# A change to a kernel

A Trainium2 kernel in Tile. Each change is traced through the code before it is run; then its result is given, and at the end why.

## The inputs

From the reference program:

~~~python
D_MODEL = 2048
BATCH = 1
SEQ = 256
DEPTH = 1
N_SUB = 3
D_FF = 5632
POOL_WINDOWS = (2, 4, 8, 16)
POOL_GROUPS = len(POOL_WINDOWS)
POOL_GROUP_W = D_MODEL // 8
POOL_W = POOL_GROUPS * POOL_GROUP_W
HEAD_DIM = 64
N_HEADS = 16
N_KV_HEADS = 2
GQA_GROUP = N_HEADS // N_KV_HEADS
WINDOW = 128
BLK = 128
NUM_BUCKETS = 32
MAX_EXACT = NUM_BUCKETS // 2
REL_MAX_DIST = 128
EPS = 1e-6
NEG_INF = -1e30
IN_SPLITS = (POOL_W, N_HEADS * HEAD_DIM, N_KV_HEADS * HEAD_DIM, N_KV_HEADS * HEAD_DIM, D_MODEL, D_MODEL)
IN_W = sum(IN_SPLITS)
kernel_name = "hybrid_pool_swa_gated_macaron_block"
_drawn_inputs = setup_inputs
def setup_inputs(seed: int = 0) -> dict:
    key = jax.random.key(seed)
    ks = jax.random.split(key, 24)
    L = DEPTH
    def dense(k, shape, fan_in):
        return jax.random.normal(k, shape, jnp.float32) * (fan_in ** -0.5)
    def gain(k, shape, s=0.05):
        return 1.0 + s * jax.random.normal(k, shape, jnp.float32)
    return {
        "x": jax.random.normal(ks[0], (BATCH, SEQ, D_MODEL), jnp.float32),
        "c": jax.random.normal(ks[1], (BATCH, D_MODEL), jnp.float32),
        "w_ada": dense(ks[2], (L, D_MODEL, 3 * N_SUB * D_MODEL), D_MODEL),
        "b_ada": 0.02 * jax.random.normal(ks[3], (L, 3 * N_SUB * D_MODEL), jnp.float32),
        "g_ffn1": gain(ks[4], (L, D_MODEL)),
        "w_ffn1_gu": dense(ks[5], (L, D_MODEL, 2 * D_FF), D_MODEL),
        "w_ffn1_down": dense(ks[6], (L, D_FF, D_MODEL), D_FF),
        "g_mix": gain(ks[7], (L, D_MODEL)),
        "w_in": dense(ks[8], (L, D_MODEL, IN_W), D_MODEL),
        "pool_mix": dense(ks[9], (L, POOL_GROUPS, POOL_GROUP_W, POOL_GROUP_W), POOL_GROUP_W),
        "pool_scale": gain(ks[10], (L, POOL_W), 0.1),
        "w_pool_up": dense(ks[11], (L, POOL_W, D_MODEL), POOL_W),
        "q_gain": gain(ks[12], (L, HEAD_DIM)),
        "k_gain": gain(ks[13], (L, HEAD_DIM)),
        "sinks": jax.random.normal(ks[14], (L, N_HEADS), jnp.float32),
        "rel_bias": 0.5 * jax.random.normal(ks[15], (NUM_BUCKETS, N_HEADS), jnp.float32),
        "w_attn_up": dense(ks[16], (L, N_HEADS * HEAD_DIM, D_MODEL), N_HEADS * HEAD_DIM),
        "w_o": dense(ks[17], (L, D_MODEL, D_MODEL), D_MODEL),
        "g_ffn2": gain(ks[18], (L, D_MODEL)),
        "w_ffn2_gu": dense(ks[19], (L, D_MODEL, 2 * D_FF), D_MODEL),
        "w_ffn2_down": dense(ks[20], (L, D_FF, D_MODEL), D_FF),
    }
def setup_inputs(seed=0):
    import zlib
    import numpy as np
    out = dict(_drawn_inputs(seed))
    spreads = {}
    factors = {'g_ffn1': 2.735,
     'g_mix': 3.112,
     'q_gain': 8.0,
     'k_gain': 8.0,
     'sinks': 21.376,
     'g_ffn2': 3.079}
    for name, (base, spread) in spreads.items():
        noise = np.random.default_rng([zlib.crc32(name.encode()), seed]).standard_normal(out[name].shape)
        drawn = base * np.exp(spread * noise) if base else spread * noise
        out[name] = __import__('jax').numpy.asarray(drawn.astype(out[name].dtype))
    for name, factor in factors.items():
        out[name] = (out[name] * factor).astype(out[name].dtype)
    return out
~~~

## The kernel

This version passes the check below. Parts that the changes do not touch are left out, as marked.

~~~python
from contextlib import ExitStack
import concourse.bass as bass
import concourse.tile as tile
from concourse import mybir
from concourse._compat import with_exitstack
from concourse.masks import make_identity
F32 = mybir.dt.float32
F32R = mybir.dt.float32r
BF16 = mybir.dt.bfloat16
AF = mybir.ActivationFunctionType
ALU = mybir.AluOpType
AX = mybir.AxisListType
P = 128
D = 2048
S = 256
T = S // P
DFF = 5632
KD = D // P
KF = DFF // P
NH, NKV, HD = 16, 2, 64
POOL_WINDOWS = (2, 4, 8, 16)
PW = 1024
GW = 256
EPS = 1e-6
NEG = -1e30
CW = 512
# ... lines 27 to 37 stand in the diff
                pool_mix, pool_scale, w_pool_up, q_gain, k_gain, sinks, rel_bias, w_attn_up,
                w_o, g_ffn2, w_ffn2_gu, w_ffn2_down, pool_w, onehot, out):
    nc = tc.nc
    pool = lambda name, bufs=1, **kw: ctx.enter_context(tc.tile_pool(name=name, bufs=bufs, **kw))
    const = pool("const")
    sb = pool("sb")
    ps = pool("ps", space=bass.MemoryType.PSUM)
    dram = pool("dram", space=bass.MemoryType.DRAM)
    uid = [0]
    def nm(s):
        uid[0] += 1
        return f"{s}_{uid[0]}"
    def t_(shape, tag, bufs=1, dt=F32):
        return sb.tile(list(shape), dt, tag=tag, bufs=bufs, name=nm(tag))
    cur, rr = [0], [0]
    def bank_at(i, shape):
        return ps.tile(list(shape), F32, tag=f"bank{i}", name=nm("bank"))
    def bank(shape=(P, CW)):
        rr[0] = (rr[0] + 1) % 4
        return bank_at((1 - cur[0]) * 4 + rr[0], shape)
    ident = const.tile([P, P], F32, name="ident")
    make_identity(nc, ident)
    ones_f = const.tile([P, P], F32, name="ones_f")
# ... lines 61 to 73 stand in the diff
        w = a.shape[1]
        hi = t_([P, w], "t2", T2, F32R)
        lo = t_([P, w], "t2", T2, F32R)
        nc.scalar.copy(hi, a)
        nc.vector.tensor_tensor(lo, a, hi.bitcast(F32), ALU.subtract)
# ... lines 79 to 85 stand in the diff
        m = mcol[:, j, k:k + n]
        nc.vector.tensor_reduce(m, d, AX.X, ALU.add)
        i, o = j // 3, j % 3
        bc = bcol[:, (2 * i + o) * KD + k:(2 * i + o) * KD + k + n]
        if o == 0:
            nc.vector.tensor_tensor(m, m, bc, ALU.add)
        else:
            nc.vector.scalar_tensor_tensor(out=m, in0=m, scalar=1.0, in1=bc, op0=ALU.add, op1=ALU.add)
            nc.vector.tensor_tensor(m, m, gcol[:, i * KD + k:i * KD + k + n], ALU.mult)
    def ada_item(j, c0, i, a):
        if i == 0:
            a.append(t_([P, SW], "acc", 2))
            if j % 3 == 2:
                nc.gpsimd.memset(a[0], 0.0)
                nc.sync.dma_start(a[0][0:1, :], b_ada[0:1, j * D + c0:j * D + c0 + SW])
        raw = t_([P, 2, SW], "raw", RAW)
        nc.sync.dma_start(raw, ada_v[:, 2 * i:2 * i + 2, j * D + c0:j * D + c0 + SW])
        for k in range(2):
            sc = cs[:, 2 * i + k:2 * i + k + 1]
            if i == k == 0 and j % 3 != 2:
                nc.vector.tensor_scalar_mul(a[0], raw[:, k, :], sc)
            else:
                nc.vector.scalar_tensor_tensor(out=a[0], in0=raw[:, k, :], scalar=sc, in1=a[0],
                                               op0=ALU.mult, op1=ALU.add)
        if i < 7:
# ... lines 111 to 130 stand in the diff
    class Set:
        def __init__(self, w, nk, cols, stat, flip=True):
            self.w, self.nk, self.stat = w, nk, stat
            c0, cw = self.cols = cols
            self.chunks = [(o, min(CW, cw - o)) for o in range(0, cw, CW)]
            if flip:
                cur[0] = 1 - cur[0]
            self.banks = [[bank_at(cur[0] * 4 + 2 * t + i, (P, w)) for i, (_, w) in enumerate(self.chunks)]
                          for t in range(T)]
        def load(self, k0, n):
            c0, cw = self.cols
# ... lines 142 to 148 stand in the diff
                wh, wl = wx[:, 0, :], wx[:, 1, :]
            else:
# ... lines 151 to 157 stand in the diff
            first, last = k == k0, k == (self.nk if k1 is None else k1) - 1
            sl = slice(t * P, (t + 1) * P)
            ch = [(i, slice(*self.chunks[i])) for i in range(len(self.chunks))]
            ch = [(i, slice(o.start, o.start + o.stop)) for i, o in ch if chunks is None or i in chunks]
            for i, o in ch:
                nc.tensor.matmul(self.banks[t][i], hi[:, sl], wh[:, o], start=first, stop=False)
            for i, o in ch:
                nc.tensor.matmul(self.banks[t][i], lo[:, sl], wh[:, o], start=False, stop=False)
            for i, o in ch:
                nc.tensor.matmul(self.banks[t][i], hi[:, sl], wl[:, o], start=False, stop=last)
        def step(self, k, raw_k, k0=0, k1=None):
            item = self.prep(k, raw_k)
            for t in range(T):
                self.mm(item, t, None, k0, k1)
    def run(s, hooks=None, k0=0, k1=None):
        grp = min(2 * SW // s.cols[1], 4)
        k1 = s.nk if k1 is None else k1
        for ka in range(k0, k1, grp):
            n = min(grp, k1 - ka)
            raw = s.load(ka, n)
            for k in range(n):
                s.step(ka + k, raw[:, k, :])
                if hooks and (ka + k) in hooks:
                    hooks[ka + k]()
            sidec[0] += sidec[1]
            while side and sidec[0] >= 1:
                sidec[0] -= 1
                side.pop(0)()
        return s.banks
    def pair_T(src, f0, dst_fn):
        b = bank()
        for f in range(2):
            for t in range(T):
                nc.tensor.transpose(b[:, (2 * f + t) * P:(2 * f + t + 1) * P], src(t, f0 + f), ident)
        dst_fn(f0, b)
    ssq = const.tile([P, T, 5], F32, name="ssq")
    nc.gpsimd.memset(ssq, 2 * EPS)
    st = const.tile([P, 8, T], F32, name="st")
    def sumsq(t, n):
        junk = t_([P, CW], "junk", 1, BF16)
        nc.scalar.activation(junk, x_sb[:, t, n * CW:(n + 1) * CW], AF.Square, scale=(D / 2) ** -0.5,
                             accum_out=ssq[:, t, n:n + 1])
    def rsqrt2(v2, s0, r0, a):
        nc.scalar.activation(s0, v2, AF.Sqrt, scale=0.5)
        nc.vector.reciprocal(r0, s0)
        if v2.shape[1] == 1:
            nc.vector.scalar_tensor_tensor(out=a, in0=v2, scalar=r0, in1=r0, op0=ALU.mult, op1=ALU.mult)
        else:
            nc.vector.tensor_tensor(a, r0, r0, ALU.mult)
            nc.vector.tensor_tensor(a, a, v2, ALU.mult)
        nc.vector.tensor_scalar(a, a, -0.25, 1.5, ALU.mult, ALU.add)
    def rstd(t):
        v2, s0, r0, a = (st[:, i, t:t + 1] for i in range(4))
        nc.vector.tensor_reduce(v2, ssq[:, t, :], AX.X, ALU.add)
        rsqrt2(v2, s0, r0, a)
    def scaled(n, t):
        xn = t_([P, CW], "t2", T2)
        nc.vector.tensor_scalar(xn, x_sb[:, t, n * CW:(n + 1) * CW], st[:, 2, t:t + 1], st[:, 3, t:t + 1],
                                ALU.mult, ALU.mult)
        return xn
    def h_T(xn):
        b = bank()
# ... lines 220 to 228 stand in the diff
            if fine:
                nc.vector.tensor_scalar(h[:, f, :], src, g_, b_, ALU.mult, ALU.add)
                nc.scalar.copy(hh[d(k, 1)], h[:, f:f + 1, :])
                nc.vector.tensor_tensor(hl[d(k, 1)], h[:, f:f + 1, :], hh[d(k, 1)].bitcast(F32), ALU.subtract)
            else:
                nc.scalar.activation(h[:, f, :], src, AF.Identity, scale=g_, bias=b_)
        if not fine:
            e = d(4 * n, 4)
            nc.scalar.copy(hh[e], h)
            nc.vector.tensor_tensor(hl[e], h, hh[e].bitcast(F32), ALU.subtract)
    def h_tok(n, t, jb, hh, hl):
# ... lines 240 to 261 stand in the diff
                cs_ = slice(c0 + i * CW, c0 + (i + 1) * CW)
                y = t_([P, CW], "t2", T2)
                nc.vector.tensor_tensor(y, banks[t][i], gates[jgate][:, cs_], ALU.mult)
                nc.vector.tensor_tensor(x_sb[:, t, cs_], x_sb[:, t, cs_], y, ALU.add)
                after(t, (c0 + i * CW) // CW)
    def sqrt_table():
        nc.scalar.activation(st[:, 6, 0:1], ssq[:, 1, 1:2], AF.Sqrt)
    def tail(s, c0, jgate, after):
        items = []
# ... lines 271 to 284 stand in the diff
        tl = tail(s, c0, jgate, sumsq)
# ... lines 286 to 292 stand in the diff
        n = nxt(lambda k: (hh[:, k, :], hl[:, k, :]))
        items = []
# ... lines 295 to 310 stand in the diff
        run(n, {5: ht(2), 9: ht(3)}, TAIL)
        return n.banks, hh, hl
    def store_T(src, f0, n, actT):
        def dst(f, b):
            k = f0 // P + f
            nc.scalar.copy(actT[:, k:k + 2, :].rearrange("p a b -> p (a b)"), b)
        return [lambda f=f: pair_T(lambda t, f: src[:, t, f * P:(f + 1) * P], f, dst) for f in range(0, n // P, 2)]
    def silu_to(sg, g):
        for t in range(T):
            for i in range(len(g[0])):
                nc.scalar.activation(sg[:, t, i * CW:(i + 1) * CW], g[t][i], AF.Silu)
    def times(sg, u):
        for t in range(T):
            for i in range(len(u[0])):
                a = sg[:, t, i * CW:(i + 1) * CW]
                nc.vector.tensor_tensor(a, u[t][i], a, ALU.mult)
    def hook(fs):
        return {3: lambda: [f() for f in fs]} if fs else None
    def ffn(w_gu, w_down, hh, hl, actT, f0, pend, sg, g, jgate, after):
        stat = lambda k: (hh[:, k, :], hl[:, k, :])
        while f0 < DFF:
            fw = min(SW, DFF - f0)
            if sg is None:
                if g is None:
                    g = run(Set(w_gu, KD, (f0, fw), stat), hook(pend))
                    pend = []
                sg = t_([P, T, fw], "sg", 1)
                silu_to(sg, g)
                g = None
            times(sg, run(Set(w_gu, KD, (DFF + f0, fw), stat), hook(pend)))
# ... lines 341 to 385 stand in the diff
    bcol = const.tile([P, KB], F32, name="bcol")
    grow = t_([KG, P], "t2", T2)
    for i, g in enumerate((g_ffn1, g_mix, g_ffn2, pool_scale)):
        n = g.shape[1] // P
        nc.sync.dma_start(grow[i * KD:i * KD + n, :], g[0].rearrange("(k p) -> k p", p=P))
    brow = t_([KB, P], "t2", T2)
    for i in range(3):
        nc.sync.dma_start(brow[2 * KD * i:2 * KD * (i + 1), :],
                          b_ada[0, 3 * i * D:(3 * i + 2) * D].rearrange("(k p) -> k p", p=P))
    for col, row in ((gcol, grow), (bcol, brow)):
        n = row.shape[0]
        b = bank((P, n))
        nc.tensor.transpose(b, row, ident[:n, :n])
        nc.vector.tensor_copy(col, b)
    psc = gcol[:, 3 * KD:]
    for t in range(T):
# ... lines 402 to 407 stand in the diff
    part = [actT[:, a:a + 8, :].rearrange("p a b -> p (a b)").rearrange("p (t n) -> p t n", t=T)
# ... lines 409 to 428 stand in the diff
                        h_tok(n + 1, t, 0, hh, hl)
            for t in range(T):
                for c_ in range(2):
                    a = part[i][:, t, c_ * CW:(c_ + 1) * CW]
                    b = s.banks[t][c_]
                    if n == 0:
                        nc.scalar.copy(a, b)
                    else:
                        nc.vector.tensor_tensor(a, b, a, ALU.add)
                    if n == 3 and i % 2 == 0:
                        nc.scalar.activation(a, a, AF.Silu)
                    if n == 3 and i % 2 == 1:
# ... lines 441 to 447 stand in the diff
    rel = const.tile([NB + 1, NH], F32, name="rel")
    nc.gpsimd.memset(rel[NB:NB + 1, :], NEG)
    nc.sync.dma_start(rel[0:NB, :], rel_bias)
    oh = t_([NB + 1, TOE], "t2", T2)
    nc.sync.dma_start(oh, onehot)
    toe = dram.tile([NH, TOE], F32, name="toe")
    def toeplitz():
        bt = bank((P, TOE))
        nc.tensor.matmul(bt[:NH, :], rel, oh, start=True, stop=True)
        rt = t_([NH, TOE], "t2", T2)
        nc.vector.tensor_copy(rt, bt[:NH, :])
        nc.sync.dma_start(toe, rt)
    toeplitz()
    sink = const.tile([P, NH], F32, name="sink")
    nc.sync.dma_start(sink, sinks[0:1, :].to_broadcast([P, NH]))
    gq = const.tile([P, 2], F32, name="gq")
    for hf in range(2):
        nc.sync.dma_start(gq[hf * HD:(hf + 1) * HD, 0:1], q_gain[0].rearrange("(p o) -> p o", o=1))
        nc.sync.dma_start(gq[hf * HD:(hf + 1) * HD, 1:2], k_gain[0].rearrange("(p o) -> p o", o=1))
    nc.vector.tensor_scalar_mul(gq[:, 0:1], gq[:, 0:1], HD ** -0.5)
    flip = const.tile([P, P], F32, name="flip")
    nc.gpsimd.memset(flip, 0.0)
    nc.gpsimd.affine_select(out=flip, in_=flip, compare_op=ALU.not_equal, fill=1.0, base=-(P - 1),
                            pattern=[[1, P]], channel_multiplier=1)
    def carve(o, *shape):
        n = 1
        for s_ in shape:
            n *= s_
        assert o + n <= KF * S
        a = big[:, o:o + n]
        if len(shape) == 2:
            return a.rearrange("p (a b) -> p a b", b=shape[1])
        return a.rearrange("p (a b c) -> p a b c", b=shape[1], c=shape[2])
    def evac(banks, dst):
        for t in range(T):
            for i, b in enumerate(banks[t]):
                w = b.shape[1]
                nc.scalar.copy(dst[:, t, i * CW:i * CW + w], b)
    b, hh, hl = transition(s, SW, 2, 3, lambda stat: Set(WI, KD, (QO, PW), stat, flip=False))
    big = t_([P, KF * S], "big", 1)
    q_sb = carve(0, T, PW)
    mixT = carve(0, 8, S)
    attnT = carve(2048, 8, S)
    u_sb = carve(4096, T, PW)
    kv_sb = carve(6144, T, 256)
    qT = carve(6656, 8, S)
    kT = carve(8704, NKV, S)
    vR = carve(9216, T, P)
    lg = carve(9472, 4, TOE)
    poolw = carve(9472, 4, TOE)
# ... lines 498 to 504 stand in the diff
    qs = const.tile([P, 6, T, NQK], F32, name="qs")
    def qk_norm():
        for t in range(T):
            for o, src, h0, nh in ((0, q_sb, 0, 8), (CW, q_sb, 8, 8), (0, kv_sb, NH, NKV)):
                w = nh * HD
                sq = t_([P, w], "t2", T2)
                nc.vector.tensor_tensor(sq, src[:, t, o:o + w], src[:, t, o:o + w], ALU.mult)
                nc.vector.tensor_reduce(qs[:, 0, t, h0:h0 + nh], sq.rearrange("p (h d) -> p h d", d=HD), AX.X, ALU.add)
        nc.vector.tensor_scalar(qs[:, 1], qs[:, 0], 2.0 / HD, 2 * EPS, ALU.mult, ALU.add)
        rsqrt2(qs[:, 1], qs[:, 2], qs[:, 3], qs[:, 4])
        nc.vector.tensor_tensor(qs[:, 5], qs[:, 3], qs[:, 4], ALU.mult)
        for t in range(T):
            q3 = q_sb[:, t, :].rearrange("p (h d) -> p h d", d=HD)
            nc.vector.tensor_tensor(q3, q3, qs[:, 5, t, 0:NH].unsqueeze(2).to_broadcast([P, NH, HD]), ALU.mult)
            k3 = kv_sb[:, t, 0:P].rearrange("p (h d) -> p h d", d=HD)
            nc.vector.tensor_tensor(k3, k3, qs[:, 5, t, NH:NQK].unsqueeze(2).to_broadcast([P, NKV, HD]), ALU.mult)
        for a in range(0, 8, 2):
            def dst(f0, b):
                nc.scalar.activation(qT[:, f0:f0 + 2, :].rearrange("p a b -> p (a b)"), b, AF.Copy, scale=gq[:, 0:1])
            pair_T(lambda t, f: q_sb[:, t, f * P:(f + 1) * P], a, dst)
        b = bank()
# ... lines 526 to 532 stand in the diff
        nc.scalar.activation(kT.rearrange("p a b -> p (a b)"), b, AF.Copy, scale=gq[:, 1:2])
        b = bank((P, S))
        for t in range(T):
            nc.tensor.matmul(b[:, t * P:(t + 1) * P], flip, kv_sb[:, t, P:2 * P], start=True, stop=True)
        nc.scalar.copy(vR.rearrange("p a b -> p (a b)"), b)
    HB = 4
# ... lines 539 to 555 stand in the diff
            nc.vector.tensor_tensor(m[:, blk, :], m[:, blk, :], sink[:, h0:h0 + HB], ALU.max)
            nc.vector.tensor_tensor(es[:, blk, :], sink[:, h0:h0 + HB], m[:, blk, :], ALU.subtract)
        nc.vector.tensor_scalar_mul(ng, m, -1.0)
        nc.scalar.activation(es, es, AF.Exp)
        for i in range(HB):
            for blk, (a, e) in enumerate(((0, S), (S, TOE))):
                nc.scalar.activation(l[:, i, a:e], l[:, i, a:e], AF.Exp, bias=ng[:, blk, i:i + 1],
                                     accum_out=sm[:, blk, i:i + 1])
        nc.vector.tensor_tensor(dn, sm, es, ALU.add)
        nc.vector.reciprocal(rc, dn)
        for i in range(HB):
            for blk, (a, e) in enumerate(((0, S), (S, TOE))):
                nc.vector.tensor_scalar_mul(l[:, i, a:e], l[:, i, a:e], rc[:, blk, i:i + 1])
    def heads_out(h0):
        l, kv = lg, h0 // 8
        pT = t_([P, 3, HB, P], "sg", 1)
        for i in range(HB):
            b = bank((P, TOE))
            for g in range(3):
                nc.tensor.transpose(b[:, g * P:(g + 1) * P], l[:, i, g * P:(g + 1) * P], ident)
            nc.scalar.copy(pT[:, :, i, :], b.rearrange("p (g q) -> p g q", g=3))
        b1 = bank((P, 2, P))
        b0 = bank((P, 2, P))
        for hf in range(2):
            r = slice(hf * HD, (hf + 1) * HD)
            vs = slice(kv * HD, (kv + 1) * HD)
            nc.tensor.matmul(b1[r], vR[:, 1, vs], pT[:, 0, hf::2, :], start=True, stop=False)
            nc.tensor.matmul(b1[r], vR[:, 0, vs], pT[:, 1, hf::2, :], start=False, stop=True)
            nc.tensor.matmul(b0[r], vR[:, 0, vs], pT[:, 2, hf::2, :], start=True, stop=True)
        a = h0 // 2
        nc.vector.tensor_copy(attnT[:, a:a + 2, P:2 * P], b1)
        nc.vector.tensor_copy(attnT[:, a:a + 2, 0:P], b0)
    def pooling():
        pT_ = t_([P, 8, S], "sg", 1)
        for a in range(0, 8, 2):
            b = bank((P, 2, S))
            g = a // 2
            for f in range(2):
                lhs = lambda t: u_sb[:, t, (a + f) * P:(a + f + 1) * P]
                nc.tensor.matmul(b[:, f, :], lhs(0), poolw[:, g, 0:S], start=True, stop=False)
                nc.tensor.matmul(b[:, f, P:S], lhs(1), poolw[:, g, S:TOE], start=False, stop=True)
            nc.vector.tensor_copy(pT_[:, a:a + 2, :], b)
        pm = t_([P, 8, GW], "raw", RAW)
        nc.sync.dma_start(pm, pool_mix[0].rearrange("g (k p) d -> p (g k) d", p=P))
        for g in range(4):
            for dd in range(2):
                b = bank((P, S))
                for k in range(2):
                    nc.tensor.matmul(b, pm[:, 2 * g + k, dd * P:(dd + 1) * P], pT_[:, 2 * g + k, :],
                                     start=k == 0, stop=k == 1)
                a = 2 * g + dd
                nc.scalar.activation(mixT[:, a, :], b, AF.Copy, scale=psc[:, a:a + 1])
    evac(run(Set(WI, KD, (UO, PW), hstat), {6: qk_norm}), u_sb)
    def sig(banks, s):
        for t in range(T):
            for i in range(2):
                nc.scalar.activation(s[:, t, i * CW:(i + 1) * CW], banks[t][i], AF.Sigmoid)
        return s
    H = lambda f, h0: (lambda: f(h0))
    hk = {1: pooling, 3: H(heads, 0), 9: lambda: (heads_out(0), heads(4)), 15: H(heads_out, 4)}
    hk2 = {1: H(heads, 8), 7: lambda: (heads_out(8), heads(12)), 13: H(heads_out, 12)}
# ... lines 617 to 629 stand in the diff
                nc.vector.tensor_tensor(a, ya[t][i], a, ALU.mult)
                nc.vector.tensor_tensor(a, a, sa[:, t, i * CW:(i + 1) * CW], ALU.add)
        def tr(sgb=sgb, half_=half_):
            def dst(f, b):
                k = half_ * 8 + f
                nc.scalar.copy(mT[:, k:k + 2, :].rearrange("p a b -> p (a b)"), b)
# ... lines 636 to 651 stand in the diff
        pass
_INS = ['x', 'c', 'w_ada', 'b_ada', 'g_ffn1', 'w_ffn1_gu', 'w_ffn1_down', 'g_mix', 'w_in', 'pool_mix',
        'pool_scale', 'w_pool_up', 'q_gain', 'k_gain', 'sinks', 'rel_bias', 'w_attn_up', 'w_o',
        'g_ffn2', 'w_ffn2_gu', 'w_ffn2_down']
_OUTS = [((1, S, D), 'float32')]
def _shape_constants():
    import numpy as np
    pw = np.zeros((4, P, TOE), np.float32)
    for g, w in enumerate(POOL_WINDOWS):
        full = np.zeros((S, S), np.float64)
        for t in range(S):
            lo = max(t + 1 - w, 0)
            full[lo:t + 1, t] = 1.0 / min(t + 1, w)
            full[t, t] -= 1.0
        pw[g, :, 0:S] = full[0:P]
        pw[g, :, S:] = full[P:, P:]
    n = np.arange(TOE) - (P - 1)
    nf = np.maximum(n, 1).astype(np.float32)
    ex = NB // 2
    large = ex + (np.log(nf / ex) / np.log(128 / ex) * (NB - ex)).astype(np.int32)
    bucket = np.where(n < ex, n, np.minimum(large, NB - 1))
    oh = np.zeros((NB + 1, TOE), np.float32)
    for a in range(TOE):
        oh[bucket[a] if 0 <= n[a] < 128 else NB, a] = 1.0
    return pw, oh
def kernel(**inputs):
    import numpy as _np
    import concourse.bacc as _bacc
# ... lines 680 to 684 left out
    for name in _INS:
        a = _np.ascontiguousarray(inputs[name])
        arrays[f"in_{name}_dram"] = a
        args.append(nc.dram_tensor(f"in_{name}_dram", a.shape, _mybir.dt.from_np(a.dtype), kind="ExternalInput").ap())
    for name, a in zip(("pool_w", "onehot"), _shape_constants()):
        arrays[f"const_{name}_dram"] = a
        args.append(nc.dram_tensor(f"const_{name}_dram", a.shape, _mybir.dt.from_np(a.dtype), kind="ExternalInput").ap())
    for i, (shape, dtype) in enumerate(_OUTS):
        dt = _mybir.dt.from_np(_np.dtype(dtype))
        args.append(nc.dram_tensor(f"out_{i}_dram", shape, dt, kind="ExternalOutput").ap())
# ... lines 695 to 698 left out
~~~

## The check

Each version is built for the chip and then run in the instruction-level simulator with its race detector on. The run must end, and the outputs must be finite and agree with the reference within bounds. A version can fail by a data race, a semaphore race, a deadlock, NaN or inf, wrong values, a read of memory that it has not written, or a refusal by the build. The simulator fills memory that was never written with NaN and refuses most reads of bytes that still belong to an earlier tile. Tile gives a tile its slot at its first write; tiles of one tag take their slots in the order in which the code first writes them, while other ready work may be reordered; a deadlock over slots is found when the kernel is built.

## Change 1, to the kernel above

~~~diff
--- before.py
+++ after.py
@@ -27,11 +27,9 @@
 SW = 1024
 NB = 32
 TOE = 384
-RAW = 5
-T2 = 4
+RAW = 6
+T2 = 3
 TAIL = 4
-KPE = 8
-XAT = 4
 NS = 6
 @with_exitstack
 def trunk_layer(ctx, tc, x, c, w_ada, b_ada, g_ffn1, w_ffn1_gu, w_ffn1_down, g_mix, w_in,
@@ -61,13 +59,13 @@
     nc.gpsimd.memset(ones_f, 1.0)
     ones = const.tile([P, P], F32R, name="ones")
     nc.vector.tensor_copy(ones, ones_f)
-    half = const.tile([P, P], F32R, name="half")
-    nc.vector.tensor_scalar_mul(half, ones_f, 0.5)
-    c_sb = const.tile([P, KD], F32, name="c_sb")
-    nc.sync.dma_start(c_sb, c[0].rearrange("(p k) -> p k", p=P))
+    c_row = t_([KD, P], "t2", T2)
+    nc.sync.dma_start(c_row, c[0].rearrange("(k p) -> k p", p=P))
+    cb = bank((P, KD))
+    nc.tensor.transpose(cb, c_row, ident[:KD, :KD])
     cs = const.tile([P, KD], F32, name="cs")
-    nc.scalar.activation(cs, c_sb, AF.Silu)
-    ada_v = w_ada[0].rearrange("(p k) n -> p k n", p=P)
+    nc.scalar.activation(cs, cb, AF.Silu)
+    ada_v = w_ada[0].rearrange("(k p) n -> p k n", p=P)
     mcol = const.tile([P, 9, KD], F32, name="mcol")
     gates = {}
     def acc_sum(b, a, lhs):
@@ -79,7 +77,7 @@
         nc.tensor.matmul(b, lhs, hi, start=True, stop=False)
         nc.tensor.matmul(b, lhs, lo, start=False, stop=True)
     def mod_col(j, b, c0):
-        k, n = c0 // P, CW // P
+        k, n = c0 // P, b.shape[1] // P
         d = t_([P, n, P], "t2", T2)
         nc.vector.tensor_tensor(d, b.rearrange("p (a q) -> p a q", a=n),
                                 ident.unsqueeze(1).to_broadcast([P, n, P]), ALU.mult)
@@ -111,20 +109,19 @@
             return
         for o in range(0, SW, CW):
             b = bank()
-            acc_sum(b, a[0][:, o:o + CW], half if j in (2, 8) else ones)
+            acc_sum(b, a[0][:, o:o + CW], ones)
             if j % 3 == 2:
                 if j not in gates:
                     gates[j] = t_([P, D], "gate", 1)
-                nc.scalar.copy(gates[j][:, c0 + o:c0 + o + CW], b)
+                nc.scalar.activation(gates[j][:, c0 + o:c0 + o + CW], b, AF.Copy, scale=1.0 if j == 5 else 0.5)
             else:
                 mod_col(j, b, c0 + o)
     side, sidec = [], [0, 0]
     def ada_side(js, rate):
         sidec[:] = [0, rate]
-        for j in js:
-            for c0 in range(0, D, SW):
-                a = []
-                side.extend(lambda j=j, c0=c0, i=i, a=a: ada_item(j, c0, i, a) for i in range(8))
+        for j, c0 in js:
+            a = []
+            side.extend(lambda j=j, c0=c0, i=i, a=a: ada_item(j, c0, i, a) for i in range(8))
     def flush():
         while side:
             side.pop(0)()
@@ -142,7 +139,7 @@
             raw = t_([P, n, cw], "raw", RAW)
             nc.sync.dma_start(raw, self.w[k0 * P:(k0 + n) * P, c0:c0 + cw].rearrange("(k p) n -> p k n", p=P))
             return raw
-        def prep(self, k, raw_k, extra=False):
+        def prep(self, k, raw_k, extra=False, fine=False):
             c0, cw = self.cols
             if extra:
                 wx = t_([P, 2, cw], "sg", 1, F32R)
@@ -151,7 +148,10 @@
                 wh = t_([P, cw], "wh", 3, F32R)
                 wl = t_([P, cw], "wl", 3, F32R)
             nc.scalar.copy(wh, raw_k)
-            nc.vector.tensor_tensor(wl, raw_k, wh.bitcast(F32), ALU.subtract)
+            step = CW if fine else cw
+            for o in range(0, cw, step):
+                e = slice(o, o + step)
+                nc.vector.tensor_tensor(wl[:, e], raw_k[:, e], wh[:, e].bitcast(F32), ALU.subtract)
             return k, wh, wl, self.stat(k)
         def mm(self, item, t, chunks=None, k0=0, k1=None):
             k, wh, wl, (hi, lo) = item
@@ -220,9 +220,9 @@
         for f in range(4):
             nc.tensor.transpose(b[:, f * P:(f + 1) * P], xn[:, f * P:(f + 1) * P], ident)
         return b
-    def h_mod(b, n, t, jb, hh, hl, fine=False):
+    def h_mod(b, n, t, jb, hh, hl, fine=False, fs=range(4)):
         h = t_([P, 4, P], "t2", T2)
-        ks = [(f, 4 * n + f) for f in range(4)]
+        ks = [(f, 4 * n + f) for f in fs]
         d = lambda k, w: (slice(None), slice(k, k + w), slice(t * P, (t + 1) * P))
         for f, k in ks:
             g_, b_, src = mcol[:, jb + 1, k:k + 1], mcol[:, jb, k:k + 1], b[:, f * P:(f + 1) * P]
@@ -240,22 +240,25 @@
         h_mod(h_T(scaled(n, t)), n, t, jb, hh, hl)
     def new_h():
         return t_([P, KD, S], "hh", 1, F32R), t_([P, KD, S], "hl", 1, F32R)
-    def split_stat(src, alloc):
+    def split_stat(src, kept=None):
         cache = {}
+        def halves(hi, lo, k, n):
+            nc.scalar.copy(hi, src[:, k:k + n, :])
+            nc.vector.tensor_tensor(lo, src[:, k:k + n, :], hi.bitcast(F32), ALU.subtract)
+            return hi, lo
         def stat(k):
-            g = k // 2
-            if g not in cache:
-                cache.pop(g - 2, None)
-                n = min(2, src.shape[1] - 2 * g)
-                hi, lo = alloc()
-                nc.scalar.copy(hi[:, :n, :], src[:, 2 * g:2 * g + n, :])
-                nc.vector.tensor_tensor(lo[:, :n, :], src[:, 2 * g:2 * g + n, :], hi[:, :n, :].bitcast(F32), ALU.subtract)
-                cache[g] = (hi, lo)
-            hi, lo = cache[g]
-            return hi[:, k % 2, :], lo[:, k % 2, :]
+            ka = k - k % 2
+            c = cache if kept is None or not 4 <= k < 4 + KD else kept[2]
+            if ka not in c:
+                n = min(2, src.shape[1] - ka)
+                if c is cache:
+                    hl_ = [t_([P, 2, S], tag, 2, F32R)[:, :n, :] for tag in ("sh", "sl")]
+                else:
+                    hl_ = [a[:, ka - 4:ka - 2, :] for a in kept[:2]]
+                c[ka] = halves(*hl_, ka, n)
+            hi, lo = c[ka]
+            return hi[:, k - ka, :], lo[:, k - ka, :]
         return stat
-    def small_split():
-        return t_([P, 2, S], "sh", 2, F32R), t_([P, 2, S], "sl", 2, F32R)
     def residual(banks, c0, jgate, after, toks=range(T)):
         for t in toks:
             for i in range(2):
@@ -271,14 +274,15 @@
         for ka in range(s.nk - TAIL, s.nk, 2):
             raw = s.load(ka, 2)
             for k in range(2):
-                items.append(s.prep(ka + k, raw[:, k, :], extra=len(items) == TAIL - 1))
+                items.append(s.prep(ka + k, raw[:, k, :], extra=len(items) == TAIL - 1, fine=True))
         for i in range(2):
             for it in items:
                 s.mm(it, 0, (i,))
         residual(s.banks, c0, jgate, after, (0,))
         yield
-        for it in items:
-            s.mm(it, 1)
+        for i in range(2):
+            for it in items:
+                s.mm(it, 1, (i,))
         yield
         residual(s.banks, c0, jgate, after, (1,))
     def transition(s, c0, jgate, jb, nxt):
@@ -286,7 +290,6 @@
         next(tl)
         rstd(0)
         xn = scaled(0, 0)
-        xn2 = scaled(1, 0)
         next(tl)
         hh, hl = new_h()
         h_mod(h_T(xn), 0, 0, jb, hh, hl, True)
@@ -295,16 +298,15 @@
         for ka in range(0, TAIL, 2):
             raw = n.load(ka, 2)
             for k in range(2):
-                items.append(n.prep(ka + k, raw[:, k, :], extra=len(items) == TAIL - 1))
+                items.append(n.prep(ka + k, raw[:, k, :], extra=len(items) == TAIL - 1, fine=True))
         next(tl, None)
         rstd(1)
         xn = scaled(0, 1)
-        b2 = h_T(xn2)
         for it in items:
             n.mm(it, 0)
         h_mod(h_T(xn), 0, 1, jb, hh, hl, True)
-        h_mod(b2, 1, 0, jb, hh, hl)
-        h_tok(1, 1, jb, hh, hl)
+        for t in range(T):
+            h_tok(1, t, jb, hh, hl)
         for it in items:
             n.mm(it, 1)
         ht = lambda m: (lambda: [h_tok(m, t, jb, hh, hl) for t in range(T)])
@@ -341,45 +343,42 @@
             pend = store_T(sg, f0, fw, actT)
             sg = None
             f0 += fw
-        s = Set(w_down, KF, (0, SW), split_stat(actT, small_split))
+        kept = (*new_h(), {})
+        s = Set(w_down, KF, (0, SW), split_stat(actT, kept))
         b = run(s, hook(pend))
         residual(b, 0, jgate, after)
         if jgate == 2:
             sqrt_table()
-        s = Set(w_down, KF, (SW, SW), split_stat(actT, small_split))
+        s = Set(w_down, KF, (SW, SW), split_stat(actT, kept))
         run(s, None, 0, KF - TAIL)
         flush()
         return s
     x_sb = const.tile([P, T, D], F32, name="x_sb")
-    def ada_block(n, kpe):
+    def ada_block(c0, w, shared):
         acc, banks = [], []
-        def f(i):
-            raw = t_([P, 2, 2, CW], "raw", RAW)
+        nk = SW // w
+        def f(k0):
+            raw = t_([P, nk, 2, w], "raw", RAW)
             for j in (1, 0):
-                o = j * D + n * CW
-                nc.sync.dma_start(raw[:, :, j, :], ada_v[:, 2 * i:2 * i + 2, o:o + CW])
-            if i == 0:
-                banks.extend(bank() for _ in range(2))
-                acc.append(t_([P, 2, CW], "acc", 2))
-            for k in range(2):
-                kk = 2 * i + k
-                sc = cs[:, kk:kk + 1]
-                if kk < kpe:
+                nc.sync.dma_start(raw[:, :, j, :], ada_v[:, k0:k0 + nk, j * D + c0:j * D + c0 + w])
+            if k0 == 0:
+                banks.extend(bank((P, w)) for _ in range(2))
+                acc.append(t_([P, 2, w], "acc", 2))
+            for kk in range(k0, k0 + nk):
+                sc, r = cs[:, kk:kk + 1], raw[:, kk - k0]
+                if shared and kk % 2 == 0:
                     for j in range(2):
-                        nc.tensor.matmul(banks[j], sc.to_broadcast([P, P]), raw[:, k, j, :], start=kk == 0, stop=False)
-                elif kk == kpe:
-                    nc.vector.tensor_scalar_mul(acc[0], raw[:, k], sc)
+                        nc.tensor.matmul(banks[j], sc.to_broadcast([P, P]), r[:, j, :], start=kk == 0, stop=False)
+                elif kk == (1 if shared else 0):
+                    nc.vector.tensor_scalar_mul(acc[0], r, sc)
                 else:
-                    nc.vector.scalar_tensor_tensor(out=acc[0], in0=raw[:, k], scalar=sc, in1=acc[0],
+                    nc.vector.scalar_tensor_tensor(out=acc[0], in0=r, scalar=sc, in1=acc[0],
                                                    op0=ALU.mult, op1=ALU.add)
-            if i == 7:
+            if k0 + nk == KD:
                 for j in (1, 0):
-                    nc.tensor.matmul(banks[j], ones_f, acc[0][:, j, :], start=kpe == 0, stop=True)
-                    mod_col(j, banks[j], n * CW)
-        return [lambda i=i: f(i) for i in range(8)]
-    first = ada_block(0, KPE)
-    for f in first[:XAT]:
-        f()
+                    nc.tensor.matmul(banks[j], ones_f, acc[0][:, j, :], start=not shared, stop=True)
+                    mod_col(j, banks[j], c0)
+        return [lambda k0=k0: f(k0) for k0 in range(0, KD, nk)]
     nc.sync.dma_start(x_sb, x[0].rearrange("(t p) d -> p t d", p=P))
     KG, KB = 3 * KD + PW // P, 6 * KD
     gcol = const.tile([P, KG], F32, name="gcol")
@@ -402,6 +401,8 @@
         for n in range(4):
             sumsq(t, n)
         rstd(t)
+    for f in ada_block(0, 256, True):
+        f()
     hh, hl = new_h()
     hstat = lambda k: (hh[:, k, :], hl[:, k, :])
     actT = t_([P, KF, S], "big", 1)
@@ -409,20 +410,24 @@
             for a in (20, 28, 36, 12, None, 4)[:NS] if a]
     part.insert(4, t_([P, T, SW], "sg", 1))
     cols = [(i // 2 * SW + i % 2 * DFF, SW) for i in range(NS)]
-    for f in first[XAT:]:
-        f()
+    xT = [h_T(scaled(0, t)) for t in range(T)]
     for t in range(T):
-        h_mod(h_T(scaled(0, t)), 0, t, 0, hh, hl, True)
+        h_mod(xT[t], 0, t, 0, hh, hl, True, (0, 1))
     for n in range(4):
-        nxt = ada_block(n + 1, 0) if n < 3 else []
+        nxt = ada_block((n + 1) * CW, CW, False) if n < 3 else []
         for i in range(NS):
             s = Set(w_ffn1_gu[0], KD, cols[i], hstat)
             for q in range(2):
                 k0 = 4 * n + 2 * q
+                if n == i == 0 and q == 1:
+                    for f in ada_block(256, 256, True):
+                        f()
+                    for t in range(T):
+                        h_mod(xT[t], 0, t, 0, hh, hl, True, (2, 3))
                 raw = s.load(k0, 2)
                 for k in range(2):
                     s.step(k0 + k, raw[:, k, :], 4 * n, 4 * n + 4)
-                if nxt:
+                if nxt and (n or i):
                     nxt.pop(0)()
                 if n < 3 and 2 * i + q == 8:
                     for t in range(T):
@@ -441,7 +446,7 @@
                         g = part[i - 1][:, t, c_ * CW:(c_ + 1) * CW]
                         nc.vector.tensor_tensor(g, a, g, ALU.mult)
     pend = sum((store_T(part[2 * i], i * SW, SW, actT) for i in range(NS // 2)), [])
-    ada_side([2, 4, 3, 7], 0.76)
+    ada_side([(j, c) for j in (2, 4, 3) for c in (0, SW)] + [(7, 0)], 0.74)
     s = ffn(w_ffn1_gu[0], w_ffn1_down[0], hh, hl, actT, NS // 2 * SW, pend, part[4] if NS == 5 else None, None, 2, sumsq)
     WI = w_in[0]
     QO, KO, UO, GA, GB = PW, PW + NH * HD, 0, PW + NH * HD + 2 * NKV * HD, PW + NH * HD + 2 * NKV * HD + D
@@ -498,7 +503,7 @@
     sa_ = carve(4096, T, SW)
     mT = carve(6144, KD, S)
     nc.sync.dma_start(poolw, pool_w.rearrange("g p n -> p g n"))
-    ada_side([5, 6], 0.42)
+    ada_side([(j, c) for j in (5, 6) for c in (0, SW)] + [(7, SW)], 0.56)
     evac(b, q_sb)
     evac(run(Set(WI, KD, (KO, 256), hstat)), kv_sb)
     NQK = NH + NKV
@@ -526,7 +531,7 @@
         for kv in range(NKV):
             for t in range(T):
                 o = kv * S + (T - 1 - t) * P
-                kd = t_([P, 2, HD], "kd", 2)
+                kd = t_([P, 2, HD], "t2", T2)
                 for r in range(2):
                     nc.vector.tensor_copy(kd[:, r, :], kv_sb[:, t, kv * HD:(kv + 1) * HD])
                 nc.tensor.matmul(b[:, o:o + P], kd.rearrange("p a b -> p (a b)"), flip, start=True, stop=True)
@@ -539,17 +544,18 @@
     am = const.tile([P, 8, 2, HB], F32, name="am")
     def heads(h0):
         l, kv = lg, h0 // 8
-        bias = t_([P, HB, S], "bias", 1)
-        nc.sync.dma_start(bias, bass.AP(tensor=toe[:].tensor, offset=toe[:].offset + h0 * TOE,
-                                        ap=[[1, P], [TOE, HB], [1, S]]))
+        bias = [t_([P, 2, S], "sh", 2) for _ in range(2)]
+        for i in range(2):
+            nc.sync.dma_start(bias[i], bass.AP(tensor=toe[:].tensor, offset=toe[:].offset + (h0 + 2 * i) * TOE,
+                                               ap=[[1, P], [TOE, 2], [1, S]]))
         for i in range(HB):
             h = h0 + i
             r = slice((h % 2) * HD, (h % 2 + 1) * HD)
             b = bank((P, TOE))
             nc.tensor.matmul(b[:, 0:S], qT[r, h // 2, P:2 * P], kT[r, kv, :], start=True, stop=True)
             nc.tensor.matmul(b[:, S:TOE], qT[r, h // 2, 0:P], kT[r, kv, P:2 * P], start=True, stop=True)
-            nc.vector.tensor_tensor(l[:, i, 0:S], b[:, 0:S], bias[:, i, :], ALU.add)
-            nc.vector.tensor_tensor(l[:, i, S:TOE], b[:, S:TOE], bias[:, i, 0:P], ALU.add)
+            nc.vector.tensor_tensor(l[:, i, 0:S], b[:, 0:S], bias[i // 2][:, i % 2, :], ALU.add)
+            nc.vector.tensor_tensor(l[:, i, S:TOE], b[:, S:TOE], bias[i // 2][:, i % 2, 0:P], ALU.add)
         m, ng, sm, es, rc, dn = (am[:, i] for i in range(6))
         for blk, (a, e) in enumerate(((0, S), (S, TOE))):
             nc.vector.tensor_reduce(m[:, blk, :], l[:, :, a:e], AX.X, ALU.max)
@@ -617,13 +623,13 @@
     for half_ in range(2):
         c0 = half_ * SW
         sa = sig(run(Set(WI, KD, (GA + c0, SW), hstat), hk), sa_)
-        yp = run(Set(w_pool_up[0], 8, (c0, SW), split_stat(mixT, small_split)))
+        yp = run(Set(w_pool_up[0], 8, (c0, SW), split_stat(mixT)))
         for t in range(T):
             for i in range(2):
                 a = sa[:, t, i * CW:(i + 1) * CW]
                 nc.vector.tensor_tensor(a, yp[t][i], a, ALU.mult)
         sgb = sig(run(Set(WI, KD, (GB + c0, SW), hstat), hk2 if half_ == 0 else None), t_([P, T, SW], "sg", 1))
-        ya = run(Set(w_attn_up[0], 8, (c0, SW), split_stat(attnT, small_split)))
+        ya = run(Set(w_attn_up[0], 8, (c0, SW), split_stat(attnT)))
         for t in range(T):
             for i in range(2):
                 a = sgb[:, t, i * CW:(i + 1) * CW]
@@ -636,16 +642,16 @@
             for f in range(0, 8, 2):
                 pair_T(lambda t, f: sgb[:, t, f * P:(f + 1) * P], f, dst)
         hk = {3: tr}
-    residual(run(Set(w_o[0], KD, (0, SW), split_stat(mT, small_split)), hk), 0, 5, sumsq)
+    residual(run(Set(w_o[0], KD, (0, SW), split_stat(mT)), hk), 0, 5, sumsq)
     sqrt_table()
-    s = Set(w_o[0], KD, (SW, SW), split_stat(mT, small_split))
+    s = Set(w_o[0], KD, (SW, SW), split_stat(mT))
     run(s, None, 0, KD - TAIL)
     flush()
     ov = out[0].rearrange("(t p) d -> p t d", p=P)
     def store(t, n):
         nc.sync.dma_start(ov[:, t, n * CW:(n + 1) * CW], x_sb[:, t, n * CW:(n + 1) * CW])
     g, hh, hl = transition(s, SW, 5, 6, lambda stat: Set(w_ffn2_gu[0], KD, (0, SW), stat, flip=False))
-    ada_side([8], 0.15)
+    ada_side([(8, 0), (8, SW)], 0.15)
     actT = t_([P, KF, S], "big", 1)
     s = ffn(w_ffn2_gu[0], w_ffn2_down[0], hh, hl, actT, 0, [], None, g, 8, store)
     for _ in tail(s, SW, 8, store):
~~~

### Trace

1. Hunks in order.
 - Constants: `RAW` 5→6, `T2` 4→3; `KPE` and `XAT` removed.
 - Setup: `half` and `c_sb` go; `c_row` (tag t2), bank `cb` and a transpose build `cs`; `ada_v` becomes `(k p)`.
 - `mod_col`: `n` comes from `b.shape[1]`.
 - `ada_item`: always `ones`; the gate scale moves to the evacuation. `ada_side` takes pairs.
 - `prep(fine)`: `wl` is written in 512-column pieces.
 - `h_mod(fs)`: a subset of four blocks.
 - `split_stat`: tags sh/sl, plus `kept` in tags hh/hl.
 - `tail`, `transition`: chunk order; `xn2` and `b2` dropped.
 - `ffn`: `kept` shared by two Sets.
 - `ada_block(c0, w, shared)`: new shapes, `KD/nk` items.
 - First FFN: `xT` banks held, second 256 columns moved inside the loop, `nxt` popped only when `n or i`.
 - `kd` to t2, bias to sh, side rates changed.

2. Does the `c` layout still match? `c_row` is `[16,128]` and its transpose gives `cs[p,k] = silu(c[k*128+p])`. `ada_v` is `(k p) n -> p k n`, so row `k*128+p` meets the same factor. The transpose input has 16 partitions with `ident[:16,:16]`. ScalarE may read PSUM. Consistent.

3. Gate scale: the earlier `half` applied to j in (2, 8); now `scale=1.0 if j == 5 else 0.5`, and this branch sees only j = 2, 5, 8. Same values.

4. Space in bytes per partition.
 - sb: t2 3·2048=6144; acc 8192; raw 6·8192=49152; gate 8192; wh+wl 24576; sg 8192; hh+hl 32768; big 45056; sh+sl 8192; junk 1024. Sum 191488.
 - const: ident, ones_f, ones, flip 2048; cs 64; mcol 576; ssq 40; st 64; x_sb 16384; gcol 224; bcol 384; rel 64; sink 64; gq 8; qs 864; am 256. Sum 21040.
 - Total 212528 against about 212992 (224−16 KiB). Padding ssq and gq to 32 bytes adds 48. This fits with about 416 bytes left. Undisplayed constants would be common to both versions, and the net growth is only 8192−2048−4096−1024−576=448.

5. `T2=3`: how many t2 tiles are open at once? `acc_sum` holds hi and lo; `grow` and `brow` are two; `oh` and `rt` are two; in `transition`, `xn` is followed only by matmuls before `h_T(xn)`, then h. Each tile three places later is first written after its predecessor's last access in code order. No cycle.

6. `kept`: k=4 gives `a[:,0:2]`, k=19 gives ka=18 and `a[:,14:16]`, inside 16. The second Set finds `kept[2]` filled and re-reads. The old hh is last read by the gate/up runs before. `transition` calls `new_h()` after k reaches 39. The tail's ka=40 and 42 use two sh slots of two. Sound.

7. bias in sh: `heads` runs only in the GA and GB runs, which use `hstat`, so no split tile is open. Each `heads` reads both bias tiles before it ends. Closed by bufs=2.

8. PSUM around `xT`. At that point `cur[0]` is 0, so `bank()` gives banks 4..7. `xT` holds two of them. The first `Set` flips cur to 1 and takes banks 4..7 too. Its q=0 matmuls therefore need both `xT` tiles released, and these are read again by `h_mod(xT[t], ..., (2, 3))` at q=1. Is that a cycle? The later reader needs mcol blocks 2,3 from `ada_block(256, 256, True)`, whose banks are 0..3. Its four raw tiles plus one Set raw tile make five of six; wh holds two of three; hh blocks 2,3 are not what the blocked k=0,1 matmuls read. Nothing in that chain needs the Set's banks, and ready work may be reordered ahead, so no cycle appears. It does rest on that reordering.

9. Now the modulation columns. `ada_block(0, 256, True)` has nk=4 and items k0=0,4,8,12, with `mod_col` at k0=12: n=2, mcol blocks 0,1. These are read by `h_mod(..., (0, 1))`. The 256 call writes blocks 2,3 before the (2, 3) reads. Good for n=0.

10. Blocks 4..7: `nxt = ada_block(512, 512, False)`, nk=2, `range(0, 16, 2)` gives eight items. Only the last, k0=14, satisfies `if k0 + nk == KD` and calls `mod_col`. Trips at n=0, index 2i+q: 0 and 1 have i=0, so `if nxt and (n or i)` pops nothing. Index 2 pops k0=0, 3→2, 4→4, 5→6, 6→8, 7→10, 8→12, 9→14.

11. In the same trip at index 8, straight after the pop, stands `if n < 3 and 2 * i + q == 8:` with `h_tok(n + 1, t, 0, hh, hl)`. So `h_tok(1, t, 0, ...)` runs when seven items are done. It calls `h_mod`, which takes `mcol[:, 1, k:k+1]` and `mcol[:, 0, k:k+1]` for k=4..7 as scale and bias. Who has written those? `mcol` has no memset in the printed lines; its printed writer is `mod_col`, and so far it ran only for blocks 0..3. The old loop popped at indices 0..7, so all eight items were finished there.

12. Does reordering rescue it? The read precedes the write in code order, so Tile records a write-after-read and keeps the k0=14 `mod_col` after the read. The read finds unwritten bytes on every schedule. For n=1 and 2, pops at indices 0..7 complete in time, so only n=0 is hit.

13. Other places: `fine` pieces cover 1024 columns in two; the side lists total 56 items for j=2,4,3,7(first half), and `flush()` precedes their use in `transition`. j=7's second half is written during the mixer, before its use at jb=6. Fine.

14. Weighing: step 8 is a possible trouble that appears to resolve. Step 11 is certain: scale and bias for hidden blocks 4..7 are read one pop too early, from memory still holding the simulator's NaN fill. The forecast is a read of never-written memory, whose NaN would follow into hh if it were let through.

Verdict before the run: it reads memory that it has not written, or goes out of bounds (chance of passing: 4 in 100).

### Result

The version read memory that it had not written, or went out of bounds.

~~~text
RuntimeError: Attempt to read data for sbuf tensor mcol_81 (id: 11) accessed memory that's uninitialized
~~~

## Trying a fix

Step 11 names this fault: mcol_81 is the unwritten `mcol` that `h_tok(1, t, 0, hh, hl)` reads at index 8. The eighth pop comes at index 9, so the guard must be 9, which keeps the deliberate `(n or i)` delay.

~~~diff
--- before.py
+++ after.py
@@ -430,5 +430,5 @@
                 if nxt and (n or i):
                     nxt.pop(0)()
-                if n < 3 and 2 * i + q == 8:
+                if n < 3 and 2 * i + q == 9:
                     for t in range(T):
                         h_tok(n + 1, t, 0, hh, hl)
~~~

At index 9 the pop writes blocks 4..7 just before `h_tok`, and later trips finish at index 7. The last item's banks share tags 4..7 with the Set of i=4, but its matmuls are already issued and its evacuation needs no t2 tile, so no cycle arises. No space is added. The remaining risk is a later fault that the first one hid; a pass is likely. Chance of passing: 88 in 100.

The patched version passed the check.

The pass confirms that, with `== 9`, `h_tok` no longer reads `mcol` blocks too early, and that no later fault fails the check; the patched version was not run on a chip. This cures the fault. The try said that the guard must be 9, which is too strict: 9 is the earliest index that works, and by the pop table 10 or 11 would also come after the eighth pop. The late start of the pops stays. Given up is one index of distance between `h_tok` and the next trip, also at n=1 and 2, where 8 was already late enough. No other printed place needs mending.

## Why change 1 failed

The rule is about code order: the write must stand before the read that needs it, because Tile keeps a later write behind an earlier read. Before the change `nxt` was popped from index 0, so its eighth item ran at index 7, one index ahead of `h_tok`. By the failing order a chip would also be harmed, scaling hidden blocks 4..7 by whatever those bytes held. Not run there.

The trace in hindsight. The forecast was right. Step 11 decided it, using the pop table of step 10, and step 12 rightly excluded rescue by reordering. Recounted: the space sum is 191488 + 21040 = 212528 bytes, and the side list has 7 · 8 = 56 items. Step 8, on `xT` sharing banks 4..7 with the first `Set`, rested on ready work being reordered ahead of the blocked matmuls, which the check's description allows. The failing version itself was built and reached the simulator, and a deadlock over slots is found when the kernel is built, so step 8 is no deadlock. The same build settles the slot-deadlock doubts of steps 5 to 7 and the fit in step 4. The patched version keeps all these parts and passed the whole check.

To carry over. When a change delays the start of a list of deferred work items popped one per loop trip, recount the trip on which the last item runs and compare it with the first reader of what only that last item writes.
